# A change to a kernel

A Trainium2 kernel in raw Bass. Each change is traced through the code before it is run; then its result is given, and at the end why.

## The inputs

From the reference program:

~~~python
D_MODEL = 1024
BATCH = 1
SEQ = 1024
DEPTH = 1
CHUNK = 64
D_MIX = D_MODEL
W_GROUP = D_MIX // 4
GMLP_GROUPS = 4
GMLP_DG = W_GROUP // GMLP_GROUPS
GMLP_CHUNK = 128
DSA_HEADS = 4
DSA_HEAD_DIM = W_GROUP // DSA_HEADS
IDX_HEADS = 8
IDX_DIM = 32
DSA_TOPK = 256
DSA_QBLK = 128
POOL_GROUPS = 4
POOL_DG = W_GROUP // POOL_GROUPS
POOL_WINDOWS = (2, 4, 8, 16)
SWA_HEADS = 4
SWA_KV_HEADS = 2
SWA_HEAD_DIM = W_GROUP // SWA_HEADS
SWA_WINDOW = 128
REL_BUCKETS = 32
REL_MAX_DIST = 1024
D_FF = 2816
CONV_WIDTH = 3
EPS = 1e-6
NEG_INF = -1e30
IN_WIDTHS = (2 * W_GROUP,
             W_GROUP, W_GROUP, W_GROUP,
             IDX_HEADS * IDX_DIM, IDX_DIM, IDX_HEADS,
             W_GROUP,
             W_GROUP,
             SWA_KV_HEADS * SWA_HEAD_DIM,
             SWA_KV_HEADS * SWA_HEAD_DIM)
N_IN = (2 * W_GROUP + 3 * W_GROUP + IDX_HEADS * IDX_DIM + IDX_DIM + IDX_HEADS
        + W_GROUP + W_GROUP + 2 * SWA_KV_HEADS * SWA_HEAD_DIM)
def setup_inputs(seed: int = 0) -> dict:
    key = jax.random.key(seed)
    ks = jax.random.split(key, 20)
    def nrm(k, shape, s):
        return jax.random.normal(k, shape, jnp.float32) * s
    return {
        "x": nrm(ks[0], (BATCH, SEQ, D_MODEL), 1.0),
        "c": nrm(ks[1], (BATCH, D_MODEL), 1.0),
        "w_ada": nrm(ks[2], (DEPTH, D_MODEL, 6 * D_MODEL), 0.5 * D_MODEL ** -0.5),
        "b_ada": nrm(ks[3], (DEPTH, 6 * D_MODEL), 0.01),
        "norm1_g": 1.0 + nrm(ks[4], (DEPTH, D_MODEL), 0.02),
        "norm2_g": 1.0 + nrm(ks[5], (DEPTH, D_MODEL), 0.02),
        "w_in": nrm(ks[6], (DEPTH, D_MODEL, N_IN), D_MODEL ** -0.5),
        "gmlp_ws": nrm(ks[7], (DEPTH, GMLP_GROUPS, GMLP_CHUNK, GMLP_CHUNK), GMLP_CHUNK ** -0.5),
        "gmlp_bs": 1.0 + nrm(ks[8], (DEPTH, GMLP_GROUPS, GMLP_CHUNK), 0.02),
        "pool_w": nrm(ks[9], (DEPTH, POOL_GROUPS, POOL_DG, POOL_DG), POOL_DG ** -0.5),
        "pool_scale": 0.5 + nrm(ks[10], (DEPTH, W_GROUP), 0.1),
        "swa_sinks": nrm(ks[11], (DEPTH, SWA_HEADS), 0.5),
        "rel_bias": nrm(ks[12], (REL_BUCKETS, DSA_HEADS + SWA_HEADS), 0.5),
        "mix_out_g": 1.0 + nrm(ks[13], (DEPTH, D_MIX), 0.02),
        "w_out": nrm(ks[14], (DEPTH, D_MIX, D_MODEL), D_MIX ** -0.5),
        "ffn_w_up": nrm(ks[15], (DEPTH, D_MODEL, 2 * D_FF), D_MODEL ** -0.5),
        "ffn_conv_w": nrm(ks[16], (DEPTH, CONV_WIDTH, D_FF), CONV_WIDTH ** -0.5),
        "ffn_conv_b": nrm(ks[17], (DEPTH, D_FF), 0.01),
        "ffn_w_down": nrm(ks[18], (DEPTH, D_FF, D_MODEL), D_FF ** -0.5),
        "final_g": 1.0 + nrm(ks[19], (D_MODEL,), 0.02),
    }
def setup_inputs(seed=0):
    import zlib
    import numpy as np
    out = dict(_drawn_inputs(seed))
    spreads = {}
    factors = {'b_ada': 3.544,
     'norm1_g': 5.956,
     'norm2_g': 8.0,
     'gmlp_bs': 8.0,
     'swa_sinks': 8.0,
     'mix_out_g': 8.0,
     'ffn_conv_b': 8.0,
     'final_g': 2.83}
    for name, (base, spread) in spreads.items():
        noise = np.random.default_rng([zlib.crc32(name.encode()), seed]).standard_normal(out[name].shape)
        drawn = base * np.exp(spread * noise) if base else spread * noise
        out[name] = __import__('jax').numpy.asarray(drawn.astype(out[name].dtype))
    for name, factor in factors.items():
        out[name] = (out[name] * factor).astype(out[name].dtype)
    return out
~~~

## The kernel

This version passes the check below. Parts that the changes do not touch are left out, as marked.

~~~python
from contextlib import ExitStack
import numpy as np
import concourse.bass as bass
from concourse import mybir
F32 = mybir.dt.float32
F32R = mybir.dt.float32r
ALU = mybir.AluOpType
ACT = mybir.ActivationFunctionType
AX = mybir.AxisListType.X
P = 128
D = 1024
S = 1024
KD = D // P
NBLK = S // P
HALF = 512
HB = HALF // P
W = 256
# ... lines 18 to 22 left out
IDX_HEADS, IDX_DIM = 8, 32
HEADS, HD = 4, 64
# ... lines 25 to 29 left out
U_QI, U_KIWI, U_Q, U_K, U_V, U_C, U_DQ, U_DK, U_DV, U_A = 0, 2, 3, 5, 7, 9, 11, 13, 14, 15
N_IN = 19
# ... lines 32 to 40 left out
    at, n = {}, 0
    for b in TOP_BLOCKS:
        at[b] = n
# ... lines 44 to 48 left out
def build(nc, a, out):
    with ExitStack() as ctx:
        def at(name, shape, offset):
            return nc.alloc_sbuf_tensor_at(name, shape, F32, offset=BASE + offset)
        def sem(name):
            return ctx.enter_context(nc.semaphore(name))
        RA, RB, RC, RD, RE, RG, RH = 0, 65536, 98304, 131072, 155648, 163840, 180736
# ... lines 56 to 67 stand in the diff
        act_lo = at("act_lo", [P, 8, HALF], RA + 16384)
        x2 = at("x2", [P, KD, HALF], RA + 32768)
        bias_0 = at("bias_0", [P, HEADS, S], RA + 49152)
        conv_in = at("conv_in", [P, 2, 2 + HALF], RA + 49152)
        conv_t = at("conv_t", [P, 2, HALF], RA + 53760)
        act_f = at("act_f", [P, 2, HALF], RA + 57856)
        h2_t = at("h2_t", [P, 2, HALF], RA + 57856)
        fin_o = at("fin_o", [P, 4, HALF], RA + 49152)
        qi = at("qi", [P, 2, S], RB)
        ki = at("ki", [P, S], RB + 8192)
        dq = at("dq", [P, 2, S], RB + 12288)
# ... lines 79 to 84 stand in the diff
        sq_x = at("sq_x", [P, 2, HALF], RB)
        sum_x = at("sum_x", [P, HALF], RB + 4096)
        diag_x = at("diag_x", [P, HALF], RB + 8192)
        h_t = at("h_t", [P, 2, HALF], RB + 12288)
        logit4 = at("logit4", [P, 4, S], RB + 8192)
        junk = at("junk", [P, 4, W], RB + 24576)
        cond = at("cond", [P, D], RB + 28672)
        x_sb = at("x_sb", [P, KD, S], RC)
        za_t = at("za_t", [P, 4, S], RC)
        kiwi = at("kiwi", [P, S], RC)
        stage = [at("stage_0", [P, S], RC + 24704), at("stage_1", [P, S], RC + 4096)]
        relu_r = at("relu_r", [P, 4, 512], RC + 8192)
        zc = [at("zc_0", [P, 16 + S], RC + 16384), at("zc_1", [P, 16 + S], RC + 20544)]
        y = at("y", [P, NBLK, D], RC)
# ... lines 99 to 104 left out
        logit = at("logit", [P, 2, S], RE)
# ... lines 106 to 118 left out
        def small(name, shape):
            t = at(name, shape, small_at[0])
            small_at[0] += -(-4 * int(np.prod(shape[1:])) // 32) * 32
            assert BASE + small_at[0] <= 229344, small_at[0]
            return t
        ident = small("ident", [P, P])
        ws_t = small("ws_t", [P, 4, P])
        pool_w = small("pool_w", [P, 2, 64])
        pool_s = small("pool_s", [P, W])
        pool_c = small("pool_c", [P, 2, 16])
# ... lines 129 to 133 left out
        conv_w = small("conv_w", [P, NF, 4])
        gm_b = small("gm_b", [P, 4])
        sinks = small("sinks", [P, HEADS])
        rel = small("rel", [32, 8])
        ada = small("ada", [P, 48])
        root_s = small("root_s", [P, HB])
        root_r = small("root_r", [P, HB])
        mod = small("mod", [P, 48])
        scale_g = small("scale_g", [P, 2, KD])
        halo = small("halo", [P, NF, 2])
        eps = small("eps", [P, 1])
        st = small("st", [P, 32])
        st2 = small("st2", [P, 32])
        st3 = small("st3", [P, 32])
# ... lines 148 to 158 stand in the diff
        f_dram = nc.dram_tensor("f_dram", (8, S + P), F32, kind="Internal")
        bias_rows = bass.AP(tensor=f_dram, offset=0, ap=[[1, P], [S + P, HEADS], [1, S]])
        def backwards(ap):
            *dims, (step, n) = ap.ap
            return bass.AP(tensor=ap.tensor, offset=ap.offset + step * (n - 1), ap=[*dims, [-step, n]])
# ... lines 164 to 168 left out
        s_eps = sem("s_eps")
# ... lines 170 to 178 left out
        s_whi, s_wlo, s_gemm = sem("s_whi"), sem("s_wlo"), sem("s_gemm")
        s_ev = sem("s_ev")
        s_wi, s_wis = sem("s_wi"), sem("s_wis")
        s_dot, s_relu, s_acc = sem("s_dot"), sem("s_relu"), sem("s_acc")
        s_max, s_rep = sem("s_max"), sem("s_rep")
        s_vt, s_ve = sem("s_vt"), sem("s_ve")
        s_gt, s_ge = sem("s_gt"), sem("s_ge")
        s_lnv, s_lns, s_vn = sem("s_lnv"), sem("s_lns"), sem("s_vn")
        s_gs, s_gy = sem("s_gs"), sem("s_gy")
        s_pad, s_pl, s_pm, s_py = sem("s_pad"), sem("s_pl"), sem("s_pm"), sem("s_py")
        s_wl, s_wm, s_wx, s_wt, s_we, s_wo, s_wy = (sem(f"s_w_{x}") for x in "l m x t e o y".split())
# ... lines 190 to 194 left out
        s_cin, s_conv, s_gelu, s_act, s_ahi, s_alo, s_c1 = (
            sem(f"s_{x}") for x in "cin conv gelu act ahi alo c1".split())
        s_fo, s_out = sem("s_fo"), [sem(f"s_out{i}") for i in range(4)]
        s_vc, s_sc_, s_pc = sem("s_vchain"), sem("s_schain"), sem("s_pchain")
        DOTS = dot_chunks()
        chain = {}
        def link(eng, s, ins):
            chain[s.name] = chain.get(s.name, 0) + 1
            ins.then_inc(s, 1)
            eng.wait_ge(s, chain[s.name])
        def half_base(h):
            return N_IN + N_HALF * h
        def group_bases(h):
            n, f, res = half_base(h) + N_OUT, 0, []
            for g, nf in enumerate(GROUPS):
                res.append((g, nf, n, n + 2 * nf, f))
                n += 2 * nf + KD
                f += nf
            return res
        N_SEQ = N_IN + 2 * N_HALF
        def ada_tiles(chunk):
# ... lines 216 to 221 stand in the diff
        early_steps = {s_: 3 if s_ < 3 else 2 for s_ in range(1, ADA_STEPS)}
        assert sum(early_steps.values()) == ROUNDS
        def raw_ready(n):
            return s_raw[n % 2], 16 * (n // 2 + 1)
        block = ctx.enter_context(nc.Block())
        @block.sync
        def _(sp):
# ... lines 229 to 231 left out
            for name, dst in (("b_ada", b_ada), ("norm_g", norm_g), ("mix_g", mix_g), ("fin_g", fin_g),
                              ("conv_w", conv_w), ("gm_b", gm_b), ("ident", ident), ("ws_t", ws_t),
                              ("pool_w", pool_w), ("pool_c", pool_c)):
                sp.dma_start(dst[:], a[name]).then_inc(s_par, 16)
            sp.dma_start(sinks[:], a["sinks"].partition_broadcast(P)).then_inc(s_par, 16)
            sp.dma_start(pool_s[:], a["pool_s"].partition_broadcast(P)).then_inc(s_par, 16)
# ... lines 238 to 242 left out
            def load(n):
                if n >= 2:
                    sp.wait_ge(s_wlo, n - 1)
                sp.dma_start(w_raw[:, n % 2], w[n]).then_inc(s_raw[n % 2], 16)
            wa = a["w_ada"].rearrange("(c p) d -> p c d", p=P)
            for i in range(4):
# ... lines 249 to 251 left out
                for half, c0 in enumerate((2 * i, KD + 2 * i)):
                    sp.dma_start(w_ada0[:, i % 2, 2 * half:2 * half + 2], wa[:, c0:c0 + 2]).then_inc(s_aw0[i], 16)
# ... lines 254 to 264 left out
            for h in range(2):
                nb = half_base(h)
                with sp.Fori(0, N_HALF // 2, 1) as i:
                    for j in range(2):
                        sp.wait_ge(s_wlo, nb + j - 1 + 2 * i)
                        sp.dma_start(w_raw[:, (nb + j) % 2], w[N_IN + j + 2 * i]
                                     ).then_inc(s_raw[(nb + j) % 2], 16)
            for n in range(N_SEQ, N_SEQ + 2):
                sp.wait_ge(s_wlo, n - 1)
                sp.dma_start(w_raw[:, n % 2], w[0]).then_inc(s_raw[n % 2], 16)
        @block.gpsimd
        def _(pool):
            def w_lo_unit(slot, ready, i=None):
                pool.wait_ge(s_whi, ready)
                pool.tensor_tensor(r(w_lo[:, slot]), w_raw[:, slot], w_hi[:, slot],
# ... lines 280 to 285 stand in the diff
            pool.wait_ge(s_par, 16 * 12)
            pool.wait_ge(s_eps, 3)
            pool.memset(ws_t[64:128, :, 0:64], 0.0).then_inc(s_eps, 1)
            pool.wait_ge(s_eps, 4)
            def ada_products(chunk):
                pool.wait_ge(s_cond, 1)
                pool.wait_ge(s_aw0[chunk], 32)
                for j in (2, 3):
                    t = w_ada0[:, chunk % 2, j]
                    pool.tensor_tensor(t, t, cond[:], ALU.mult).then_inc(s_adp, 1)
            ada_products(0)
            lo(0)
            for chunk in range(1, 4):
                ada_products(chunk)
            for n in range(N_IN):
                if n == U_C:
                    pool.wait_ge(s_nl, 16)
# ... lines 303 to 335 stand in the diff
                def pairs(base, count):
                    with pool.Fori(0, count, 1) as i:
                        for j in (2, 3):
                            w_lo_unit((base + j) % 2, base + j + 1 + 2 * i)
                pool.wait_ge(s_bi, h + 1)
                pool.wait_ge(s_mk, h + 1)
                for b in range(max(2, HB * h), HB * (h + 1)):
                    for hd in range(HEADS):
                        I = HEADS * b + hd
# ... lines 345 to 347 left out
                        pool.tensor_tensor(bias_m[:, I % 2, 0:P * (b + 1)],
                                           backwards((bias_1 if h else bias_0)[:, hd, 0:P * (b + 1)]), sc,
                                           ALU.add).then_inc(s_bm, 1)
                pairs(nb, N_OUT // 2)
                for g, nf, nu, nd, f0 in group_bases(h):
                    F = 2 + NF * h + f0
                    with pool.Fori(0, nf // 2, 1) as i:
                        for u in range(2):
# ... lines 356 to 358 left out
                            pool.tensor_tensor(r(act_lo[:, u + 2 * i]), act_f[:, u], act_hi[:, u + 2 * i],
                                               ALU.subtract).then_inc(s_alo, 1)
                    pairs(nd, KD // 2)
        @block.scalar
        def _(act):
            def slink(ins):
                link(act, s_sc_, ins)
            def split_hi(slot, ready_sem, ready, used):
                act.wait_ge(ready_sem, ready)
                if used is not None:
                    act.wait_ge(s_gemm, used)
# ... lines 370 to 418 left out
            def v_evac(g):
                act.wait_ge(s_vt, g + 1)
                col, blk = g // 2, HB * (g % 2)
                dst = v[:, blk:blk + HB, P * col:P * col + P] if col < 2 else dv[:, blk:blk + HB]
                act.activation(dst, ps[:, 6].rearrange("p (b c) -> p b c", b=HB), ACT.Copy).then_inc(s_ve, 1)
            def evac(n):
                act.wait_ge(s_gemm, n + 1)
                src = ps[:, 2 * (n % 2):2 * (n % 2) + 2].rearrange("p b c -> p (b c)")
                f = ACT.Copy
                if n == U_KIWI:
                    for g in range(4):
                        act.activation(ki[32 * g:32 * g + 32], src[0:32], ACT.Copy)
                    dst = kiwi[:]
                elif n < U_KIWI:
                    dst = qi[:, n]
                elif n < U_K:
                    dst = q[:, n - U_Q]
                elif n < U_V:
                    dst = k[:, n - U_K]
                elif n < U_C:
                    dst = stage[n - U_V][:]
                elif n < U_DQ:
                    dst = zc[n - U_C][:, 16:]
                elif n < U_DK:
                    dst = dq[:, n - U_DQ]
                elif n == U_DK:
                    dst = dk[:]
                elif n == U_DV:
                    act.wait_ge(s_vt, 4)
                    dst = stage[0][:]
                else:
                    if n == U_A:
                        act.wait_ge(s_acc, len(DOTS))
                    dst, f = za_t[:, n - U_A], ACT.Gelu_apprx_tanh
                act.activation(dst, src, f).then_inc(s_ev, 1)
# ... lines 454 to 465 left out
                    for g in range(4, 6):
                        v_evac(g)
            act.wait_ge(s_ada, 40)
            act.dma_start(swa_bias[:], bass.AP(tensor=f_dram, offset=HEADS * (S + P), ap=[[1, P], [S + P, HEADS], [1, 2 * P]])).then_inc(s_swb, 16)
# ... lines 470 to 488 stand in the diff
                        act.wait_ge(s_wo, b - 1)
                    src = ps[:, 6 if j == 0 else 1].rearrange("p (h c) -> p h c", h=4)
                    if c0:
# ... lines 492 to 497 stand in the diff
                def exps(i):
                    b = HB * h + i // 2
                    for e in range(2):
                        hd = 2 * (i % 2) + e
                        I = HEADS * b + hd
                        lg = logit4[:, I % 4, 0:P * (b + 1)]
                        act.wait_ge(s_am, I + 1)
                        act.activation(lg, lg, ACT.Exp, bias=sm_neg[:, b % 2, hd:hd + 1],
                                       accum_out=sm_sum[:, b % 2, hd:hd + 1]).then_inc(s_ax, 1)
                def probs_back(i):
                    b = HB * h + i // 2
                    for e in range(2):
                        I = HEADS * b + 2 * (i % 2) + e
# ... lines 511 to 515 left out
                            act.activation(p_t[:, I % 2, t:t + m],
                                           ps[:, 6 if n_pt[0] % 2 == 0 else 1].rearrange("p (h c) -> p h c", h=4)[:, 0:m],
                                           ACT.Copy).then_inc(s_ae, 1)
                            n_pt[0] += 1
                def y_squares(b):
# ... lines 521 to 527 stand in the diff
                    for m in range(4):
                        at_ = 4 * (b % HB) + m
                        act.activation(junk[:, m], y[:, b, W * m:W * m + W], ACT.Square,
                                       accum_out=st[:, at_:at_ + 1]).then_inc(s_yq, 1)
                exps(0)
                for i in range(2 * HB):
                    probs_back(i)
                    if i % 2 == 0 and i > 0:
                        y_squares(HB * h + i // 2 - 1)
                    if i + 1 < 2 * HB:
                        exps(i + 1)
                y_squares(HB * h + HB - 1)
                act.wait_ge(s_yq, 16 * (h + 1))
                act.activation(st2[:, 0:16], st[:, 0:16], ACT.Sqrt, bias=eps[:], scale=1.0 / W).then_inc(s_yr, 1)
# ... lines 542 to 546 left out
                for g in range(KD):
                    act.wait_ge(s_nt, KD * h + g + 1)
                    act.activation(r(y_hi[:, g]), ps[:, Y_BANKS[g % 4]], ACT.Copy, scale=mix_g[:, g:g + 1]).then_inc(s_nh, 1)
                if h == 0:
                    act.dma_start(bias_1[:], bias_rows).then_inc(s_tb, 16)
                def column_loop(base, J, q0):
                    with act.Fori(0, KD // 2, 1) as i:
                        for j in range(2):
                            hi_in(base + 2 + j, i)
                            if q0:
                                act.wait_ge(s_sa, q0 + j - 1 + 2 * i)
                                act.wait_ge(s_res, J + j + 3 + 2 * i)
                                act.activation(sq2[:, j], x2[:, j + 2 * i], ACT.Square,
                                               scale=D ** -0.5).then_inc(s_sq, 1)
# ... lines 561 to 565 left out
                if h == 1:
                    for s_ in s_out:
                        act.wait_ge(s_, 16 * 2)
                for g, nf, nu, nd, f0 in group_bases(h):
                    F = 2 + NF * h + f0
                    with act.Fori(0, nf // 2, 1) as i:
                        for u in range(2):
# ... lines 573 to 576 left out
                            act.activation(conv_t[:, u], ps[:, u], ACT.Identity, bias=conv_w[:, f0 + u + 2 * i, 3:4],
                                           scale=conv_w[:, f0 + u + 2 * i, 2:3])
# ... lines 579 to 595 left out
        def _(dve):
            def vlink(ins):
                link(dve, s_vc, ins)
# ... lines 599 to 657 left out
            def accumulate(quad):
                for i in range(4 * quad, 4 * quad + 4):
                    b, k0, n, h = DOTS[i]
                    dst = score[:, SC[b] + k0:SC[b] + k0 + n]
                    wgt = wis[:, b - 2, h:h + 1]
                    dve.wait_ge(s_relu, i + 1)
                    if h == 0:
                        dve.tensor_scalar(dst, relu_r[:, i % 4, 0:n], wgt, None, ALU.mult).then_inc(s_acc, 1)
                    else:
                        dve.wait_ge(s_acc, i)
                        dve.scalar_tensor_tensor(out=dst, in0=relu_r[:, i % 4, 0:n], scalar=wgt, in1=dst,
                                                 op0=ALU.mult, op1=ALU.add).then_inc(s_acc, 1)
# ... lines 670 to 674 left out
            def wait_apart(s_, value):
                dve.wait_ge(s_, value)
# ... lines 677 to 702 left out
            dve.wait_ge(s_rep, len(EARLY) * ROUNDS)
            for b in EARLY:
                mask_of(b)
            dve.sem_inc(s_mk, 1)
            dve.wait_ge(s_ada, 40)
# ... lines 708 to 739 stand in the diff
            vlink(dve.memset(swa_bias[0:64, :, 0:64], NEG))
            def swa_softmax(b):
                c0 = P if b == 0 else 0
                lg = logit[:, b % 2].rearrange("p (h c) -> p h c", h=HEADS)
                src = ps[:, 4 - 2 * (b % 2):6 - 2 * (b % 2)].rearrange("p a (h c) -> p (a h) c", h=2)
                dve.wait_ge(s_wl, b + 1)
                if b >= 2:
# ... lines 747 to 786 stand in the diff
            for h in range(2):
                nb = half_base(h)
                dve.wait_ge(s_tb, 16 * (h + 1))
                bias_t = bias_1 if h else bias_0
                dve.memset(bias_t[0:64, :, 0:64], NEG).then_inc(s_bi, 1)
                dve.wait_ge(s_bi, h + 1)
                def soft(i):
                    b = HB * h + i // 2
                    n = P * (b + 1)
                    for e in range(2):
                        hd = 2 * (i % 2) + e
                        I = HEADS * b + hd
# ... lines 799 to 801 left out
                        if b >= 2:
                            dve.wait_ge(s_bm, I - 7)
                            bias = bias_m[:, I % 2, 0:n]
                        else:
                            bias = backwards(bias_t[:, hd, 0:n])
                        dve.scalar_tensor_tensor(out=logit4[:, I % 4, 0:n],
                                                 in0=ps[:, 2 + 2 * e:4 + 2 * e].rearrange("p a c -> p (a c)")[:, 0:n],
                                                 scalar=HD ** -0.5, in1=bias,
                                                 op0=ALU.mult, op1=ALU.add).then_inc(s_ar, 1)
                    for e in range(2):
                        hd = 2 * (i % 2) + e
                        I = HEADS * b + hd
                        dve.wait_ge(s_ar, I + 1)
                        vlink(dve.tensor_reduce(sm_max[:, b % 2, hd:hd + 1], logit4[:, I % 4, 0:n], AX, ALU.max))
# ... lines 816 to 821 stand in the diff
                    if i % 2 == 1:
                        b = HB * h + i // 2
                        dve.wait_ge(s_ax, HEADS * (b + 1))
                        vlink(dve.reciprocal(sm_rec[:, b % 2], sm_sum[:, b % 2]))
                        dve.wait_ge(s_ao, HEADS * (b + 1))
                        dve.tensor_tensor(y[:, b, W:2 * W].rearrange("p (h c) -> p h c", h=HEADS),
                                          ps[:, 7 if b % 2 == 0 else 0, 0:W].rearrange("p (h c) -> p h c", h=HEADS),
                                          sm_rec[:, b % 2].unsqueeze(2).to_broadcast([P, HEADS, HD]),
                                          ALU.mult).then_inc(s_ay, 1)
                dve.wait_ge(s_yr, h + 1)
                vlink(dve.reciprocal(st3[:, 0:16], st2[:, 0:16]))
                for m_ in range(4):
                    dve.tensor_tensor(diag_y[:, m_], ident[:].unsqueeze(1).to_broadcast([P, HB, P]),
                                      st3[:, 0:16].rearrange("p (t m) -> p m t", m=4)[:, m_].unsqueeze(2)
                                      .to_broadcast([P, HB, P]), ALU.mult).then_inc(s_yn, 1)
                n0 = 16 + 16 * h
                for g in range(KD):
                    dve.wait_ge(s_nh, n0 + g + 1)
                    dve.scalar_tensor_tensor(out=r(y_lo[:, g]), in0=ps[:, Y_BANKS[g % 4]], scalar=mix_g[:, g:g + 1],
                                             in1=y_hi[:, g], op0=ALU.mult, op1=ALU.subtract).then_inc(s_nl, 1)
                def column_loop(base, gate, q0, beside):
                    if q0:
                        vlink(dve.memset(sum2[:], 0.0))
                    with dve.Fori(0, KD // 2, 1) as i:
                        for j in range(2):
                            dve.wait_ge(s_gemm, base + j + 1 + 2 * i)
                            o = x2[:, j + 2 * i]
                            dve.scalar_tensor_tensor(out=o, in0=ps[:, 2 + j], scalar=mod[:, bass.ds(gate + j + 2 * i, 1)],
                                                     in1=o, op0=ALU.mult, op1=ALU.add).then_inc(s_res, 1)
                            if q0:
                                dve.wait_ge(s_sq, q0 + j + 1 + 2 * i)
                                dve.wait_ge(s_sa, q0 + j + 2 * i)
                                dve.tensor_tensor(sum2[:], sum2[:], sq2[:, j], ALU.add).then_inc(s_sa, 1)
# ... lines 855 to 913 left out
        def _(pe):
# ... lines 915 to 952 left out
            def dots(quad):
                if quad == 0:
                    pe.wait_ge(s_wis, 1)
                    pe.wait_ge(s_ev, U_KIWI + 1)
                else:
                    pe.wait_ge(s_relu, 4 * quad)
                for i in range(4 * quad, 4 * quad + 4):
                    b, k0, n, h = DOTS[i]
                    rows = slice(32 * (h % 4), 32 * (h % 4) + 32)
                    pe.matmul(ps[:, 4 + i % 4, 0:n], qi[rows, h // 4, P * b:P * b + P], ki[rows, k0:k0 + n],
                              start=True, stop=True).then_inc(s_dot, 1)
            def v_turn(g, src):
                if g > 0:
                    pe.wait_ge(s_ve, g)
                for t in range(HB):
                    blk = HB * (g % 2) + t
                    tr = pe.transpose(ps[:, 6, P * t:P * t + P], src[:, P * blk:P * blk + P], ident[:])
                tr.then_inc(s_vt, 1)
            for n in range(N_IN):
                if n == DOT_UNIT:
                    pe.wait_ge(s_ev, U_KIWI + 1)
                    pe.wait_ge(s_nl, 16)
                    for b in TOP_BLOCKS:
                        mm = pe.matmul(ps[:, 6, 8 * (b - 2):8 * (b - 2) + 8], kiwi[:, P * b:P * b + P],
                                       ident[:, WI_COL:WI_COL + IDX_HEADS], start=True, stop=True)
                    mm.then_inc(s_wi, 1)
# ... lines 979 to 983 left out
                if n == 13:
                    pe.wait_ge(s_relu, len(DOTS))
                    pe.wait_ge(s_ev, U_V + 2)
                    for g in range(4):
                        v_turn(g, stage[g // 2])
                if n == 16:
                    pe.wait_ge(s_ev, U_DV + 1)
                    for g in range(4, 6):
                        v_turn(g, stage[0])
            pe.wait_ge(s_ev, N_IN)
            pe.wait_ge(s_relu, len(DOTS))
            for b in range(NBLK):
                if b >= 2:
                    pe.wait_ge(s_ge, b - 1)
                for t in range(4):
                    tr = pe.transpose(ps[:, 4 + b % 2, P * t:P * t + P], za_t[:, t, P * b:P * b + P], ident[:])
                tr.then_inc(s_gt, 1)
            pe.wait_ge(s_ve, 6)
            pe.wait_ge(s_ge, NBLK)
            pe.wait_ge(s_mod, 1)
            def swa_logits(b):
                c0 = P if b == 0 else 0
# ... lines 1006 to 1033 stand in the diff
                for h in range(HEADS):
                    for c in cs:
                        mm = pe.matmul(ps[:, 7 if b % 2 == 0 else 0, HD * h:HD * h + HD],
# ... lines 1037 to 1065 stand in the diff
                    b, t = HB * h + i // 2, i % 2
                    I = HEADS * b + 2 * t
                    n = P * (b + 1)
                    if I > 0:
                        pe.wait_ge(s_ar, I)
                    for c in range(0, n, 512):
                        w_ = min(512, n - c)
                        for e in range(2):
                            rows = slice(64 * e, 64 * e + 64)
                            mm = pe.matmul(ps[:, 2 + 2 * e + c // 512, 0:w_], q[rows, t, P * b:P * b + P],
                                           k[rows, t, c:c + w_], start=True, stop=True)
                            if c + w_ == n:
# ... lines 1078 to 1088 stand in the diff
                    b = HB * h + i // 2
                    turned = []
                    for e in range(2):
                        I = HEADS * b + 2 * (i % 2) + e
                        pe.wait_ge(s_ax, I + 1)
                        for t0 in range(0, b + 1, 4):
                            if n_pt[0] >= 2:
                                pe.wait_ge(s_ae, n_pt[0] - 1)
                            for t in range(t0, min(t0 + 4, b + 1)):
                                tr = pe.transpose(ps[:, 6 if n_pt[0] % 2 == 0 else 1, P * (t - t0):P * (t - t0) + P],
                                                  logit4[:, I % 4, P * t:P * t + P], ident[:])
                            tr.then_inc(s_at, 1)
                            n_pt[0] += 1
                        turned.append(n_pt[0])
                    for e in range(2):
                        hd = 2 * (i % 2) + e
                        I = HEADS * b + hd
# ... lines 1106 to 1108 left out
                        for t in range(b + 1):
                            mm = pe.matmul(ps[:, 7 if b % 2 == 0 else 0, HD * hd:HD * hd + HD], p_t[:, I % 2, t],
                                           v[:, t, HD * hd:HD * hd + HD], start=(t == 0), stop=(t == b))
                        mm.then_inc(s_ao, 1)
                pe.wait_ge(s_ay, HB * (h + 1))
                n0 = 16 + 16 * h
                for g in range(KD):
# ... lines 1116 to 1118 left out
                    for t in range(4):
                        tr = pe.matmul(ps[:, Y_BANKS[g % 4], P * t:P * t + P], y[:, HB * h + t, P * g:P * g + P],
                                       diag_y[:, g // 2, t], start=True, stop=True)
                    tr.then_inc(s_nt, 1)
# ... lines 1123 to 1154 left out
    rows = [1 / np.minimum(t, np.float32(w)) for w in (2, 4, 8, 16)]
# ... lines 1156 to 1167 left out
    zc, zdq = 1576, 1832
# ... lines 1169 to 1178 left out
        rows = w_down[P * f0:P * (f0 + nf)]
# ... lines 1180 to 1214 left out
    ins = {n: nc.dram_tensor(f"in_{n}", v.shape, F32, kind="ExternalInput").ap() for n, v in arrays.items()}
# ... lines 1216 to 1219 left out
~~~

## The check

Each version is built for the chip and then run in the instruction-level simulator with its race detector on. The run must end, and the outputs must be finite and agree with the reference within bounds. A version can fail by a data race, a semaphore race, a deadlock, NaN or inf, wrong values, a read of memory that it has not written, or a refusal by the build. The simulator fills memory that was never written with NaN and refuses most reads of bytes that still belong to an earlier tile. The race detector takes semaphore waits and drains, with what follows from them, as order. Queue order serves between TensorE's matmuls and transposes, except in the row-tile case below; on another engine it does not order a compute instruction's write after an earlier compute instruction's read, whatever the distance. It also counts as data races, when nothing orders them, two engines on one PSUM bank and 32-partition quadrant, reads included; two matmuls from different row tiles of one tiling mode into one bank and quadrant; and two Pool instructions in which different Q7 cores both read or both write the same 16 partitions, the cores being counted from each operand's start partition. A wait on an engine's compute instruction covers its earlier compute instructions. Most reads of SBUF or PSUM bytes last written under another tensor's name are refused, padding included.

## Change 1, to the kernel above

~~~diff
--- before.py
+++ after.py
@@ -56,12 +56,9 @@
         RM = RH + 24576
         h_hi = at("h_hi", [P, KD, S], RA)
         h_lo = at("h_lo", [P, KD, S], RA + 32768)
-        pooled = at("pooled", [P, 2, S], RA)
-        win_a = at("win_a", [P, 16 + S], RA + 8192)
-        win_b = at("win_b", [P, 16 + S], RA + 12352)
         vn = at("vn", [P, NBLK, W], RA + 16512)
         gm = at("gm", [P, NBLK, 2 * W], RA + 24704)
-        gm_sq = at("gm_sq", [P, NBLK, W], RA + 41088)
+        gm_sq = at("gm_sq", [P, 2, W], RA + 41088)
         y_hi = at("y_hi", [P, KD, HALF], RA)
         y_lo = at("y_lo", [P, KD, HALF], RA + 16384)
         act_hi = at("act_hi", [P, 8, HALF], RA)
@@ -79,6 +76,8 @@
         dk = at("dk", [P, S], RB + 20480)
         dv = at("dv", [P, NBLK, P], RB + 24576)
         swa_bias = at("swa_bias", [P, HEADS, 2 * P], RB + 28672)
+        win_a = at("win_a", [P, 16 + S], RB)
+        win_b = at("win_b", [P, 16 + S], RB + 4160)
         p_t = at("p_t", [P, 2, NBLK, P], RB)
         h2_hi = at("h2_hi", [P, KD, HALF], RB)
         h2_lo = at("h2_lo", [P, KD, HALF], RB + 16384)
@@ -148,11 +147,11 @@
         wis = small("wis", [P, len(TOP_BLOCKS), IDX_HEADS])
         tick = small("tick", [P, 1])
         top8 = small("top8", [P, len(TOP_BLOCKS), 8])
-        sm_max = small("sm_max", [P, 2, HEADS])
-        sm_neg = small("sm_neg", [P, 2, HEADS])
-        sm_sum = small("sm_sum", [P, 2, HEADS])
-        sm_snk = small("sm_snk", [P, 2, HEADS])
-        sm_rec = small("sm_rec", [P, 2, HEADS])
+        sm_max = small("sm_max", [P, 3, HEADS])
+        sm_neg = small("sm_neg", [P, 3, HEADS])
+        sm_sum = small("sm_sum", [P, 3, HEADS])
+        sm_snk = small("sm_snk", [P, 3, HEADS])
+        sm_rec = small("sm_rec", [P, 3, HEADS])
         ps = ctx.enter_context(nc.psum_tensor("ps", [P, 8, 512], F32))
         def r(ap):
             return ap.bitcast(F32R)
@@ -216,6 +215,8 @@
             return [2 * chunk, 2 * chunk + 1, KD + 2 * chunk, KD + 2 * chunk + 1]
         DOT_UNIT = 3
         DOT_STEPS = len(DOTS) // IDX_HEADS
+        U_POOL = 13
+        POOL_BANKS = ((0, 1), (6, 7))
         Y_BANKS = (0, 1, 6, 7)
         ADA_STEPS = 16
         EARLY = [b for b in TOP_BLOCKS if b not in LATE_BLOCKS]
@@ -280,6 +281,16 @@
                                    ALU.subtract).then_inc(s_wlo, 1)
             def lo(n):
                 w_lo_unit(n % 2, n + 1)
+            def plink(ins):
+                link(pool, s_pc, ins)
+            def doubled(src, win, dst, row):
+                plink(pool.tensor_tensor(dst[row:P, 2 * win - 1:], src[row:P, 2 * win - 1:],
+                                         src[row:P, win - 1:16 + S - win], ALU.add))
+            def pool_out(tile, row, sums, win):
+                rows = slice(row, row + 64)
+                plink(pool.tensor_tensor(sums[rows, 16:32], sums[rows, 16:32], pool_c[rows, tile], ALU.mult))
+                plink(pool.tensor_scalar(sums[rows, 32:], sums[rows, 32:], 1.0 / win, None, ALU.mult))
+                plink(pool.tensor_tensor(zc[tile][rows, 16:], sums[rows, 16:], zc[tile][rows, 16:], ALU.subtract))
             pool.memset(eps[:], EPS).then_inc(s_eps, 1)
             pool.memset(halo[:], 0.0).then_inc(s_eps, 1)
             pool.memset(ones[:], 1.0).then_inc(s_eps, 1)
@@ -303,33 +314,26 @@
                     pool.memset(zc[0][:, 0:16], 0.0).then_inc(s_pad, 1)
                     pool.memset(zc[1][:, 0:16], 0.0).then_inc(s_pad, 1)
                 lo(n + 1)
-            pool.wait_ge(s_ev, U_C + 2)
-            pool.wait_ge(s_gemm, N_IN)
-            pool.wait_ge(s_pad, 2)
-            def plink(ins):
-                link(pool, s_pc, ins)
-            for tile, first in ((0, 2), (1, 8)):
-                src = zc[tile]
-                bufs = [win_a, win_b]
-                cur, win, n = src, 1, 0
-                while win < 2 * first:
-                    dst = bufs[n % 2]
-                    lo_p = 64 if 2 * win == 2 * first else 0
-                    plink(pool.tensor_tensor(dst[lo_p:P, 2 * win - 1:], cur[lo_p:P, 2 * win - 1:],
-                                             cur[lo_p:P, win - 1:16 + S - win], ALU.add))
-                    prev, cur = cur, dst
-                    win, n = 2 * win, n + 1
-                for p0, s_, wn in ((0, prev, first), (64, cur, 2 * first)):
-                    rows = slice(p0, p0 + 64)
-                    o = pooled[rows, tile]
-                    plink(pool.tensor_tensor(o[:, 0:16], s_[rows, 16:32], pool_c[rows, tile], ALU.mult))
-                    plink(pool.tensor_scalar(o[:, 16:], s_[rows, 32:], 1.0 / wn, None, ALU.mult))
-                    ins = pool.tensor_tensor(o, o, src[rows, 16:], ALU.subtract)
-                    if (tile, p0) == (1, 64):
-                        ins.then_inc(s_pl, 1)
-                    else:
-                        plink(ins)
-            pool.wait_ge(s_pl, 1)
+                if n == U_POOL:
+                    pool.wait_ge(s_ev, U_C + 2)
+                    pool.wait_ge(s_dot, len(DOTS))
+                    pool.wait_ge(s_pad, 2)
+                    doubled(zc[0], 1, win_a, 0)
+                    doubled(win_a, 2, win_b, 64)
+                elif n == U_POOL + 1:
+                    pool_out(0, 0, win_a, 2)
+                elif n == U_POOL + 2:
+                    pool_out(0, 64, win_b, 4)
+                elif n == U_POOL + 3:
+                    doubled(zc[1], 1, win_a, 0)
+                    doubled(win_a, 2, win_b, 0)
+                elif n == U_POOL + 4:
+                    doubled(win_b, 4, win_a, 0)
+                    doubled(win_a, 8, win_b, 64)
+                elif n == U_POOL + 5:
+                    pool_out(1, 0, win_a, 8)
+                    pool_out(1, 64, win_b, 16)
+            pool.sem_inc(s_pl, 1)
             lo(N_IN + 1)
             for h in range(2):
                 nb = half_base(h)
@@ -470,19 +474,16 @@
             for b in range(NBLK):
                 act.wait_ge(s_gt, b + 1)
                 act.activation(gm[:, b], ps[:, 4 + b % 2], ACT.Copy).then_inc(s_ge, 1)
-            act.wait_ge(s_lnv, 1)
-            act.activation(st2[:, 0:32], st[:, 0:32], ACT.Sqrt, bias=eps[:], scale=1.0 / 64).then_inc(s_lns, 1)
             hi(N_IN + 1)
-            act.wait_ge(s_vn, 1)
             act.dma_start(bias_0[:], bias_rows).then_inc(s_tb, 16)
             for b in range(NBLK):
                 c0 = P if b == 0 else 0
                 act.wait_ge(s_wm, b + 1)
                 lg = logit[:, b % 2].rearrange("p (h c) -> p h c", h=HEADS)
                 for h in range(HEADS):
-                    act.activation(lg[:, h, c0:], lg[:, h, c0:], ACT.Exp, bias=sm_neg[:, b % 2, h:h + 1],
-                                   accum_out=sm_sum[:, b % 2, h:h + 1])
-                act.activation(sm_snk[:, b % 2], sm_snk[:, b % 2], ACT.Exp).then_inc(s_wx, 1)
+                    act.activation(lg[:, h, c0:], lg[:, h, c0:], ACT.Exp, bias=sm_neg[:, b % 3, h:h + 1],
+                                   accum_out=sm_sum[:, b % 3, h:h + 1])
+                act.activation(sm_snk[:, b % 3], sm_snk[:, b % 3], ACT.Exp).then_inc(s_wx, 1)
                 for j in range(2):
                     act.wait_ge(s_wt, 2 * b + j + 1)
                     if b >= 2 and j == 0:
@@ -492,6 +493,8 @@
                         act.activation(p_t[:, b % 2, 4 * j + 1:4 * j + 4:2], src[:, 1::2], ACT.Copy).then_inc(s_we, 1)
                     else:
                         act.activation(p_t[:, b % 2, 4 * j:4 * j + 4], src, ACT.Copy).then_inc(s_we, 1)
+            act.wait_ge(s_lnv, NBLK)
+            act.activation(st2[:, 0:32], st[:, 0:32], ACT.Sqrt, bias=eps[:], scale=1.0 / 64).then_inc(s_lns, 1)
             n_pt = [0]
             for h in range(2):
                 nb = half_base(h)
@@ -521,7 +524,7 @@
                     act.wait_ge(s_ay, b + 1)
                     if b == 0:
                         act.wait_ge(s_gy, NBLK)
-                        act.wait_ge(s_py, NBLK)
+                        act.wait_ge(s_py, 1)
                         act.wait_ge(s_wy, NBLK)
                     else:
                         act.wait_ge(s_yq, 4 * b)
@@ -708,32 +711,19 @@
             vlink(dve.tensor_tensor(mod[:, 16:48], ada[:, 16:48], b_ada[:, 16:48], ALU.add))
             vlink(dve.tensor_scalar(scale_g[:, 1], mod[:, 4 * KD:5 * KD], 1.0, None, ALU.add))
             dve.tensor_tensor(scale_g[:, 1], scale_g[:, 1], norm_g[:, 1], ALU.mult).then_inc(s_mod, 1)
-            dve.wait_ge(s_ge, NBLK)
-            v4 = gm[:, :, W:]
-            mean = st3[:, 0:32]
-            def g64(ap):
-                return ap.rearrange("p b (g c) -> p b g c", c=64)
-            def per_g(ap):
-                return ap.rearrange("p (b g) -> p b g", g=4)
-            for b in range(NBLK):
-                ins = dve.tensor_reduce(st3[:, 4 * b:4 * b + 4], v4[:, b].rearrange("p (g c) -> p g c", c=64), AX, ALU.add)
-            vlink(ins)
-            vlink(dve.tensor_scalar(mean, mean, 1.0 / 64, None, ALU.mult))
-            for b in range(NBLK):
-                ins = dve.tensor_tensor(vn[:, b].rearrange("p (g c) -> p g c", c=64),
-                                        v4[:, b].rearrange("p (g c) -> p g c", c=64),
-                                        st3[:, 4 * b:4 * b + 4].unsqueeze(2).to_broadcast([P, 4, 64]), ALU.subtract)
-            vlink(ins)
-            vlink(dve.tensor_tensor(gm_sq[:], vn[:], vn[:], ALU.mult))
-            for b in range(NBLK):
-                ins = dve.tensor_reduce(st[:, 4 * b:4 * b + 4], gm_sq[:, b].rearrange("p (g c) -> p g c", c=64), AX, ALU.add)
-            ins.then_inc(s_lnv, 1)
-            dve.wait_ge(s_lns, 1)
-            vlink(dve.reciprocal(st3[:, 0:32], st2[:, 0:32]))
-            for b in range(NBLK):
-                x_ = vn[:, b].rearrange("p (g c) -> p g c", c=64)
-                ins = dve.tensor_tensor(x_, x_, st3[:, 4 * b:4 * b + 4].unsqueeze(2).to_broadcast([P, 4, 64]), ALU.mult)
-            ins.then_inc(s_vn, 1)
+            def by_group(ap):
+                return ap.rearrange("p (g c) -> p g c", c=64)
+            def ln_stats(b):
+                mean = st3[:, 4 * b:4 * b + 4]
+                dve.wait_ge(s_ge, b + 1)
+                if b >= 2:
+                    dve.wait_ge(s_lnv, b - 1)
+                vlink(dve.tensor_reduce(mean, by_group(gm[:, b, W:]), AX, ALU.add))
+                vlink(dve.tensor_scalar(mean, mean, 1.0 / 64, None, ALU.mult))
+                vlink(dve.tensor_tensor(by_group(vn[:, b]), by_group(gm[:, b, W:]),
+                                        mean.unsqueeze(2).to_broadcast([P, 4, 64]), ALU.subtract))
+                vlink(dve.tensor_tensor(gm_sq[:, b % 2], vn[:, b], vn[:, b], ALU.mult))
+                dve.tensor_reduce(st[:, 4 * b:4 * b + 4], by_group(gm_sq[:, b % 2]), AX, ALU.add).then_inc(s_lnv, 1)
             dve.wait_ge(s_swb, 16)
             vlink(dve.memset(swa_bias[:, :, 192:256], NEG))
             vlink(dve.memset(swa_bias[64:128, :, 128:192], NEG))
@@ -747,40 +737,50 @@
                     dve.wait_ge(s_wt, 2 * b - 2)
                 vlink(dve.scalar_tensor_tensor(out=lg[:, :, c0:], in0=src[:, :, c0:], scalar=HD ** -0.5,
                                                in1=backwards(swa_bias[:, :, 0:2 * P - c0]), op0=ALU.mult, op1=ALU.add))
-                vlink(dve.tensor_reduce(sm_max[:, b % 2], lg[:, :, c0:], AX, ALU.max))
-                vlink(dve.tensor_tensor(sm_max[:, b % 2], sm_max[:, b % 2], sinks[:], ALU.max))
-                vlink(dve.tensor_tensor(sm_snk[:, b % 2], sinks[:], sm_max[:, b % 2], ALU.subtract))
-                dve.tensor_scalar(sm_neg[:, b % 2], sm_max[:, b % 2], -1.0, None, ALU.mult).then_inc(s_wm, 1)
+                vlink(dve.tensor_reduce(sm_max[:, b % 3], lg[:, :, c0:], AX, ALU.max))
+                vlink(dve.tensor_tensor(sm_max[:, b % 3], sm_max[:, b % 3], sinks[:], ALU.max))
+                vlink(dve.tensor_tensor(sm_snk[:, b % 3], sinks[:], sm_max[:, b % 3], ALU.subtract))
+                dve.tensor_scalar(sm_neg[:, b % 3], sm_max[:, b % 3], -1.0, None, ALU.mult).then_inc(s_wm, 1)
             def swa_out(b):
                 dve.wait_ge(s_wx, b + 1)
-                vlink(dve.tensor_tensor(sm_rec[:, b % 2], sm_sum[:, b % 2], sm_snk[:, b % 2], ALU.add))
-                vlink(dve.reciprocal(sm_rec[:, b % 2], sm_rec[:, b % 2]))
+                vlink(dve.tensor_tensor(sm_rec[:, b % 3], sm_sum[:, b % 3], sm_snk[:, b % 3], ALU.add))
+                vlink(dve.reciprocal(sm_rec[:, b % 3], sm_rec[:, b % 3]))
                 dve.wait_ge(s_wo, b + 1)
                 dve.tensor_tensor(y[:, b, 3 * W:].rearrange("p (h c) -> p h c", h=HEADS),
                                   ps[:, 7 if b % 2 == 0 else 0, 0:W].rearrange("p (h c) -> p h c", h=HEADS),
-                                  sm_rec[:, b % 2].unsqueeze(2).to_broadcast([P, HEADS, HD]),
+                                  sm_rec[:, b % 3].unsqueeze(2).to_broadcast([P, HEADS, HD]),
                                   ALU.mult).then_inc(s_wy, 1)
             swa_softmax(0)
-            dve.wait_ge(s_pl, 1)
+            dve.wait_ge(s_pm, 1)
+            for par in range(2):
+                cols = slice(64 * par, 64 * par + 64)
+                for q4 in range(2):
+                    ins = dve.tensor_tensor(
+                        y[:, HB * q4:HB * q4 + HB, 2 * W:3 * W].rearrange("p b (a c) -> p b a c", a=2)[:, :, :, cols],
+                        ps[:, POOL_BANKS[par][q4]].rearrange("p (b a c) -> p b a c", b=HB, a=2),
+                        pool_s[:].rearrange("p (a c) -> p a c", a=2)[:, :, cols].unsqueeze(1)
+                        .to_broadcast([P, HB, 2, 64]), ALU.mult)
+            ins.then_inc(s_py, 1)
             for b in range(NBLK):
                 if b + 1 < NBLK:
                     swa_softmax(b + 1)
-                swa_out(b)
-            for b in range(NBLK):
-                dve.wait_ge(s_gs, b + 1)
-                vlink(dve.tensor_tensor(vn[:, b].rearrange("p (g c) -> p g c", c=64),
-                                        ps[:, 6 if b % 2 == 0 else 1, 0:W].rearrange("p (g c) -> p g c", c=64),
-                                        gm_b[:].unsqueeze(2).to_broadcast([P, 4, 64]), ALU.add))
-                dve.tensor_tensor(y[:, b, 0:W], vn[:, b], gm[:, b, 0:W], ALU.mult).then_inc(s_gy, 1)
-            for b in range(NBLK):
-                dve.wait_ge(s_pm, b + 1)
-                for par, bank in enumerate((7, 0) if b % 2 == 0 else (6, 1)):
-                    cols = slice(par * 64, par * 64 + 64)
-                    ins = dve.tensor_tensor(
-                        y[:, b, 2 * W:3 * W].rearrange("p (a c) -> p a c", a=2)[:, :, cols],
-                        ps[:, bank, 0:W].rearrange("p (a c) -> p a c", a=2)[:, :, cols],
-                        pool_s[:].rearrange("p (a c) -> p a c", a=2)[:, :, cols], ALU.mult)
-                ins.then_inc(s_py, 1)
+                ln_stats(b)
+                if b >= 1:
+                    swa_out(b - 1)
+            swa_out(NBLK - 1)
+            def gmlp_outputs():
+                dve.wait_ge(s_lns, 1)
+                vlink(dve.reciprocal(st3[:, 0:32], st2[:, 0:32]))
+                for b in range(NBLK):
+                    dve.tensor_tensor(by_group(vn[:, b]), by_group(vn[:, b]),
+                                      st3[:, 4 * b:4 * b + 4].unsqueeze(2).to_broadcast([P, 4, 64]),
+                                      ALU.mult).then_inc(s_vn, 1)
+                for b in range(NBLK):
+                    dve.wait_ge(s_gs, b + 1)
+                    vlink(dve.tensor_tensor(by_group(vn[:, b]),
+                                            by_group(ps[:, 6 if b % 2 == 0 else 1, 0:W]),
+                                            gm_b[:].unsqueeze(2).to_broadcast([P, 4, 64]), ALU.add))
+                    dve.tensor_tensor(y[:, b, 0:W], vn[:, b], gm[:, b, 0:W], ALU.mult).then_inc(s_gy, 1)
             R0 = 2 * ROUNDS
             m = len(LATE_BLOCKS)
             rounds = [0]
@@ -816,6 +816,8 @@
                         dve.tensor_scalar(sm_neg[:, b % 2, hd:hd + 1], sm_max[:, b % 2, hd:hd + 1], -1.0, None,
                                           ALU.mult).then_inc(s_am, 1)
                 soft(0)
+                if h == 0:
+                    gmlp_outputs()
                 for i in range(2 * HB):
                     if i + 1 < 2 * HB:
                         soft(i + 1)
@@ -1006,28 +1008,24 @@
                 if b >= 2:
                     pe.wait_ge(s_wm, b - 1)
                 bank = 4 - 2 * (b % 2)
-                for h in range(HEADS):
+                for h in (0, 2, 1, 3):
                     rows = slice(64 * (h // 2), 64 * (h // 2) + 64)
                     mm = pe.matmul(ps[:, bank + h // 2, 2 * P * (h % 2) + c0:2 * P * (h % 2) + 2 * P],
                                    dq[rows, h % 2, P * b:P * b + P], dk[rows, P * (b - 1) + c0:P * (b + 1)],
                                    start=True, stop=True)
                 mm.then_inc(s_wl, 1)
             swa_logits(0)
+            pe.wait_ge(s_pl, 1)
             for b in range(NBLK):
-                if b + 1 < NBLK:
-                    swa_logits(b + 1)
+                for g in (0, 1, 2, 3):
+                    rows = slice(64 * (g % 2), 64 * (g % 2) + 64)
+                    at_ = P * (b % HB) + 64 * (g // 2)
+                    mm = pe.matmul(ps[:, POOL_BANKS[g % 2][b // HB], at_:at_ + 64],
+                                   zc[g // 2][rows, 16 + P * b:16 + P * b + P], pool_w[rows, g // 2],
+                                   start=True, stop=True)
+            mm.then_inc(s_pm, 1)
+            def swa_values(b):
                 cs = [1] if b == 0 else [0, 1]
-                pe.wait_ge(s_wx, b + 1)
-                lg = logit[:, b % 2].rearrange("p (h c) -> p h c", h=HEADS)
-                for j in range(2):
-                    if b >= 1:
-                        pe.wait_ge(s_we, 2 * b - 1 + j)
-                    for hh in range(2):
-                        for c in cs:
-                            at_ = P * (2 * hh + c)
-                            tr = pe.transpose(ps[:, 6 if j == 0 else 1, at_:at_ + P],
-                                              lg[:, 2 * j + hh, P * c:P * c + P], ident[:])
-                    tr.then_inc(s_wt, 1)
                 pe.wait_ge(s_we, 2 * b + 2)
                 if b >= 2:
                     pe.wait_ge(s_wy, b - 1)
@@ -1037,29 +1035,37 @@
                                        p_t[:, b % 2, 2 * h + c], dv[:, b - 1 + c, HD * (h // 2):HD * (h // 2) + HD],
                                        start=(c == cs[0]), stop=(c == 1))
                 mm.then_inc(s_wo, 1)
-            pe.wait_ge(s_vn, 1)
-            pe.wait_ge(s_eps, 4)
-            pe.wait_ge(s_we, 2 * NBLK)
             for b in range(NBLK):
-                if b >= 2:
-                    pe.wait_ge(s_gy, b - 1)
-                for g in range(4):
-                    mm = pe.matmul(ps[:, 6 if b % 2 == 0 else 1, 64 * g:64 * g + 64], ws_t[:, g],
-                                   vn[:, b, 64 * g:64 * g + 64], start=True, stop=True)
-                mm.then_inc(s_gs, 1)
-            pe.wait_ge(s_pl, 1)
-            pe.wait_ge(s_wy, NBLK)
-            pe.wait_ge(s_gy, NBLK)
-            for b in range(NBLK):
-                if b >= 2:
-                    pe.wait_ge(s_py, b - 1)
-                for g in range(4):
-                    rows = slice(64 * (g % 2), 64 * (g % 2) + 64)
-                    bank = ((7, 0) if b % 2 == 0 else (6, 1))[g % 2]
-                    mm = pe.matmul(ps[:, bank, 64 * g:64 * g + 64],
-                                   pooled[rows, g // 2, P * b:P * b + P], pool_w[rows, g // 2],
-                                   start=True, stop=True)
-                mm.then_inc(s_pm, 1)
+                if b + 1 < NBLK:
+                    swa_logits(b + 1)
+                if b == 0:
+                    pe.wait_ge(s_py, 1)
+                pe.wait_ge(s_wx, b + 1)
+                lg = logit[:, b % 2].rearrange("p (h c) -> p h c", h=HEADS)
+                for j in range(2):
+                    if b >= 1:
+                        pe.wait_ge(s_we, 2 * b - 1 + j)
+                    for hh in range(2):
+                        for c in ([1] if b == 0 else [0, 1]):
+                            at_ = P * (2 * hh + c)
+                            tr = pe.transpose(ps[:, 6 if j == 0 else 1, at_:at_ + P],
+                                              lg[:, 2 * j + hh, P * c:P * c + P], ident[:])
+                    tr.then_inc(s_wt, 1)
+                if b >= 1:
+                    swa_values(b - 1)
+            swa_values(NBLK - 1)
+            def gmlp_gating():
+                pe.wait_ge(s_eps, 4)
+                pe.wait_ge(s_we, 2 * NBLK)
+                for b in range(NBLK):
+                    pe.wait_ge(s_vn, b + 1)
+                    if b >= 2:
+                        pe.wait_ge(s_gy, b - 1)
+                    for g in range(4):
+                        mm = pe.matmul(ps[:, 6 if b % 2 == 0 else 1, 64 * g:64 * g + 64], ws_t[:, g],
+                                       vn[:, b, 64 * g:64 * g + 64], start=True, stop=True)
+                    mm.then_inc(s_gs, 1)
+                pe.wait_ge(s_gy, NBLK)
             n_pt = [0]
             for h in range(2):
                 def logits(i):
@@ -1078,11 +1084,11 @@
                                 mm.then_inc(s_al, 1)
                 if h == 0:
                     pe.wait_ge(s_wm, NBLK)
-                    pe.wait_ge(s_gy, NBLK)
-                    pe.wait_ge(s_py, NBLK)
                 else:
                     pe.wait_ge(s_res, 2 + 4 * KD)
                 logits(0)
+                if h == 0:
+                    gmlp_gating()
                 for i in range(2 * HB):
                     if i + 1 < 2 * HB:
                         logits(i + 1)
~~~

### Trace

1. The hunks, in order.
- SBUF: `pooled` is removed; `gm_sq` shrinks to 2 slots; `win_a` and `win_b` move to RB and RB+4160, over `qi` (RB..RB+8192) and `ki` (from RB+8192).
- `sm_*` grow to 3 slots; `U_POOL = 13`, `POOL_BANKS = ((0,1),(6,7))`.
- Pool: the pooling is spread over n = 13..18, writes in place into `zc`, and ends with `pool.sem_inc(s_pl, 1)`.
- ACT: the Sqrt moves after the SWA loop; `act.wait_ge(s_vn, 1)` before the `bias_0` DMA goes; slots become `b % 3`; the `s_py` wait becomes 1.
- DVE: `ln_stats(b)` per block; pool output in four ops behind `s_pm`; `swa_out` lags a block; `gmlp_outputs` follows `soft(0)`.
- PE: head order (0,2,1,3); pool matmuls read `zc`; `swa_values` lags a block; `gmlp_gating` follows `logits(0)`.

2. `win_a`, `win_b` over `qi`, `ki`. `win_b` ends at RB+8320, short of `dq` at RB+12288. The readers of `qi` and `ki` are the `dots` matmuls, and `pool.wait_ge(s_dot, len(DOTS))` precedes the first write. All dots are issued before `pe.wait_ge(s_relu, len(DOTS))` at n == 13, so no cycle forms. `p_t` later overlays RB: ACT writes it after `s_wt`, which follows `pe.wait_ge(s_pl, 1)`. Every Pool op is `plink`ed, so `sem_inc(s_pl)` follows completion of them all.

3. Pool columns read. `doubled(zc[0],1,win_a,0)` writes from column 1; `doubled(win_a,2,win_b,64)` reads from columns 3 and 1. Tile 1 writes from 1, 3, 7, 15 and reads from 1, 3, 7. `pool_out` reads from 16. All of these are written under the right name. Operands share a start partition.

4. The `bias_0` DMA at RA+49152. The old `gm_sq` spanned 41088..49280, which explains the removed `s_vn` wait; the new one ends at 43136. `gm` ends at 41088. `h_lo` lies under `bias_0`; its readers end before `s_ev` reaches N_IN, earlier in ACT's order. No overlap remains.

5. `y` (RC, 4096 bytes per block) against `zc_0` (RC+16384) and `zc_1` (RC+20544..24704). The DVE pool output writes `y` after `dve.wait_ge(s_pm, 1)`, which covers all PE reads of `zc`, and through `s_pl` the Pool accesses. `za_t` (RC..RC+16384) is read by transposes earlier on PE than the `s_pm` matmul, and is therefore covered.
A wider question: `zc[tile]` is read by PE after all units. Is `zc` intact then? `za_t` stops at 16384 and `stage_0` starts at 24704, so it is.

6. PSUM banks for the pool matmuls. Banks 0,1 take rows 0:64; banks 6,7 take rows 64:128, so the row tiles use different banks. Gemm use of banks 0..3 is covered by `pe.wait_ge(s_ev, N_IN)`, bank 6 by `s_ve >= 6`. The layout `P*(b%HB) + 64*(g//2)` matches `(b a c)`. The transposes into 6/1 follow `pe.wait_ge(s_py, 1)`. In `swa_logits`, h = 0,1 use rows 0:64 and `bank`; h = 2,3 use rows 64:128 and `bank+1`. Reordering changes neither.

7. The lagged SWA. `swa_softmax(b+1)` waits `s_wt >= 2b`, which follows `s_wx >= b`, so Exp of block b-1 is finished. Slot (b+1)%3 was last read by `swa_out(b-2)`; its add is `vlink`ed. ACT's `sm_sum` write for b+1 follows `s_wm`, hence that add. `sm_rec` slot b%3 was read by the final op of `swa_out(b-3)`; later `vlink` waits cover it. ACT's `p_t` write for b waits `s_wo >= b-1`, meaning `swa_values(b-2)`, issued in PE trip b-1. `swa_values(b)` waits `s_wy >= b-1`: `swa_out(b-2)` sits in DVE trip b-1, behind `swa_softmax(b)`, which needs only `logits(b)` and transposes of b-2. The chain has no cycle. `gm_sq` slot reuse is closed by `s_lnv >= b-1`.

8. DSA `soft(0)` against the SWA tail. It writes `sm_max`, `sm_neg` slot 0, last used by SWA block 6. `swa_out(7)` waited `s_wx >= 8`, which covers ACT's reads. `logit4` (RB+8192..24576) overlays `dq`, `dk` and `win_b`; `swa_out(7)` waited `s_wo >= 8`, covering the PE reads. `exps(0)` writes `sm_sum` slot 0 after `s_am`. Slot 1 is first rewritten for block 1, after further `vlink`s.

9. Deadlock around gating. ACT: SWA loop, `s_lnv >= 8`, Sqrt, `exps(0)`, `probs_back(0)`. DVE: `soft(0)`, `gmlp_outputs` (needs `s_lns`, then `s_gs`). PE: `logits(0)`, `gmlp_gating` (needs `s_vn`, `s_gy`). `soft(0)` needs only `logits(0)` and `s_tb`. No cycle. Banks 6/1 pass to the DSA transposes after `pe.wait_ge(s_gy, NBLK)`. Gating begins after `s_we >= 16`.

10. `vn` in `gmlp_outputs`. The in-place multiply follows a `vlink`. The later add overwrites `vn[:, b]` after `s_gs >= b+1`, which follows `s_vn >= b+1`. `gm` and `vn` lie in RA under `y_lo`, written after `s_nh`, far later. `st` is rewritten by `y_squares(0)` after `s_gy >= 8`, behind the Sqrt.

11. Bank 7 for DSA block 0. The PE writes `ps[:, 7]` for b = 0. Its last SWA reader is `swa_out(6)` on DVE (b = 6 even). Are the removed `s_wy`, `s_py` waits needed? `pe.wait_ge(s_gy, NBLK)` waits on a later DVE instruction than `swa_out(7)`, covering banks 7 and 0.

12. Banks 7 and 0 in `swa_values`: first use follows `s_py >= 1`, the last of four DVE reads. `logits(0)` on banks 2 and 4 follows `s_wm >= 8`. `ps[:, 4 + b % 2]` reads by ACT end at `s_ge >= 8`, waited by PE.

13. Pool at the second stage. `bias_m` writes previously followed `s_bi`, which DVE raised after the gmlp outputs; now `s_bi` comes before `gmlp_outputs`. The address of `bias_m` and the waits at lines 345 to 347 are left out, so this cannot be traced. `junk` over `dv` is written after `s_ay`. `lo(n+1)` at n = 13 precedes `s_ev >= 11`, long met. At n = 18, `lo(19)` waits on `s_whi >= 20` before the final `pool_out`; the ACT line issuing `hi(19)` is left out, and `lo(19)` stood before the pooling in the same way, with `s_gemm >= 18` the likely need under `split_hi`. No printed line makes it depend on `s_pl`.

14. Semaphore values. `s_lnv` counts to 8, `s_vn` to 8, `s_py`, `s_pm`, `s_pl` to 1, each from one engine. `s_pc` values follow Python order within the Pool body. The dropped `pool.wait_ge(s_gemm, N_IN)` guarded `h_hi`, which Pool no longer writes. Space grows by at most 5×32 bytes less padding: 48 bytes round to 64, against 32, so 160 bytes; the total cannot be formed.

15. Weighing. No printed line shows a fault. The riskiest new access is the Pool write of `win_a`/`win_b` over `qi` and `ki`, closed by `pool.wait_ge(s_dot, len(DOTS))`; next is the `y` write over `zc`, closed by `dve.wait_ge(s_pm, 1)`. Residual risks are the unseen placement of `bias_m` and the SBUF limit. The forecast is a pass.

Verdict before the run: it passes the check (chance of passing: 66 in 100).

### Result

The version failed with a data race.

~~~text
RaceCondition: Serialization hazard (Pool instruction with Q7 core 4 reading SBUF partitions 64-79 then Pool instruction with Q7 core 0 reading SBUF partitions 64-79): the earlier instruction is Pool instruction #41 and engine Pool is only synchronized with Pool instructions through #40 when the current instruction issues; two Q7 cores both reading, or both writing, the same 16 SBUF partitions at the same time can corrupt data and hang the Pool engine (seen on trn2 hardware). Make the Pool engine wait for the earlier instruction's completion before it issues the current one.
Earlier instruction:
I-440 :  PL TensorTensor wait:S[s_whi]>=17 out=[dt.float32r@w_lo_109_set:[[2048, 128], [1, 1024]]] in=[dt.float32@w_raw_107_set:[[2048, 128], [1, 1024]], dt.float32@w_hi_108_set:[[2048, 128], [1, 1024]]] op=AluOpType.subtract  update:S[s_wlo]++1
Current instruction:
I-441 :  PL TensorTensor out=[dt.float32@win_b_72_set+66576:[[1040, 64], [1, 16]]] in=[dt.float32@win_b_72_set+66576:[[1040, 64], [1, 16]], dt.float32@pool_c_114_set+2048:[[32, 64], [1, 16]]] op=AluOpType.mult  update:S[s_pchain]++1
~~~

## Trying a fix

Two Pool instructions with different partition starts overlap. I-440 is `lo(16)`: it waits `s_whi >= 17` and starts at partition 0, so Q7 core 4 reads partitions 64-79. At n = 15, `U_POOL + 2`, the change puts `pool_out(0, 64, win_b, 4)` right behind it. Its first operation, I-441, starts at partition 64, so core 0 reads 64-79. The preceding `plink` covers only through instruction #40, and `lo` raises `s_wlo` without a Pool wait.

A repair can make Pool wait for #41. `lo(0)` to `lo(16)` raise `s_wlo` to 17, which is n + 2. The wait belongs only here: every other pooling trip begins at partition 0, and its `plink` covers `lo` before any operation at 64; `plink` likewise completes each operation at 64 before the next `lo`.

~~~diff
--- before.py
+++ after.py
@@ -324,4 +324,5 @@
                     pool_out(0, 0, win_a, 2)
                 elif n == U_POOL + 2:
+                    pool.wait_ge(s_wlo, n + 2)
                     pool_out(0, 64, win_b, 4)
                 elif n == U_POOL + 3:
~~~

At n = 15 the wait asks for 17, exactly the count after `lo(16)`, so core 4 has finished before core 0 touches partitions 64-79. Pool waits only for an instruction it has already issued, so no new cycle arises, and neither counts nor space change. The main risk is a second fault that the early stop hid, in the overlapped DVE, ACT and PE tail or in the left-out placement of `bias_m`; the printed waits there appear to close. Chance of passing: 79 in 100.

The patched version passed the check.

The run confirms that waiting for 17 before `pool_out(0, 64, win_b, 4)` removes the reported race, and no hidden fault appeared in the check; the patched version was not run on a chip. The patch cures the fault. It gives up only the overlap of `lo(16)` with that call's first operation, keeps the rest of the change, and the printed pooling trips show no other place to mend.

## Why change 1 failed

The deciding rule comes from the check: cores are counted from each operand's start partition, so two reads can race although they share no tensor. In the old kernel the row-64 pooling operations always followed a `plink` wait.

This kernel was not run on a chip. The message reports corruption and hangs on trn2. The Trainium skill, "GPSIMD Engine Reference", agrees that consecutive Pool instructions are no barrier.

The trace in hindsight. Step 2 says "Every Pool op is `plink`ed". That is false if the `lo` units are counted: `w_lo_unit` ends in `.then_inc(s_wlo, 1)` and Pool does not wait on it before the next op. The conclusion about `s_pl` survives, because later `plink` waits cover earlier instructions, but the sentence hid the gap.

Step 3 closed with "Operands share a start partition", comparing operands within one instruction only. No step compared each new Pool op with the `lo(n + 1)` before it; step 13 looked at `lo` only for deadlock. Listing the first op after `lo` for n = 13..18 gives start rows 0, 0, 64, 0, 0, 0, and the lone 64 meets the check's printed rule on Q7 cores. The `s_eps` waits around `pool.memset(ws_t[64:128, :, 0:64], 0.0)` were a likely hint.

Step 10 is loose: `gm` runs to 41088, past `y_lo` (ending at 32768) into `x2`. Step 15's "No printed line shows a fault" is false, since the printed trip at `U_POOL + 2` shows this one, which the patched version mends with one wait.

To carry over. When Pool instructions are interleaved with other Pool work, list each pair, adjacent or not, that has no completion wait between its two instructions, with the start partition of each operand. Where both read or both write the same 16 partitions on different cores, the check needs a wait or an explicit drain between them, the wait being on the completion of the earlier one, or of a Pool compute instruction after it, even if they share no tensor.
